# A change to a kernel

A Trainium2 kernel in Tile for eight cores. Each change is traced through the code before it is run; then its result is given, and at the end why.

## The inputs

From the reference program:

~~~python
D_MODEL = 1024
BATCH = 1
SEQ = 1024
DEPTH = 1
HEAD_DIM = 64
D_MIX = 2 * D_MODEL
A_HEADS = D_MIX // 4 // HEAD_DIM
A_WIDTH = A_HEADS * HEAD_DIM
A_PATTERNS = ((128, 1), (512, 4), (2048, 16))
B_WIDTH = D_MIX // 2
B_HEADS = B_WIDTH // HEAD_DIM
B_GROUPS = 2
B_STATE = 128
B_CONV = 4
B_CHUNK = 128
C_HEADS = D_MIX // 4 // HEAD_DIM
C_KV_HEADS = 2
C_REP = C_HEADS // C_KV_HEADS
C_WIDTH = C_HEADS * HEAD_DIM
C_KV_WIDTH = C_KV_HEADS * HEAD_DIM
C_WINDOW = 128
BAND_BLOCK = 128
NORM_EPS = 1e-6
A_COLS = 4 * A_WIDTH
B_CONV_CH = B_WIDTH + 2 * B_GROUPS * B_STATE
B_COLS = B_WIDTH + B_CONV_CH + B_HEADS
C_COLS = 2 * C_WIDTH + 2 * C_KV_WIDTH
IN_COLS = A_COLS + B_COLS + C_COLS
kernel_name = "hymba_dilated_ssd_sinkswa_trunk"
_drawn_inputs = setup_float32
def setup_float32(seed: int = 0) -> dict:
    key = jax.random.key(0)
    ks = jax.random.split(key, 16)
    f32 = jnp.float32
    x = jax.random.normal(ks[0], (BATCH, SEQ, D_MODEL), f32)
    c = jax.random.normal(ks[1], (BATCH, D_MODEL), f32)
    ada_w = jax.random.normal(ks[2], (DEPTH, D_MODEL, 3 * D_MODEL), f32) * (0.5 * D_MODEL ** -0.5)
    ada_b = jax.random.normal(ks[3], (DEPTH, 3 * D_MODEL), f32) * 0.02
    pre_norm_w = 1.0 + 0.02 * jax.random.normal(ks[4], (DEPTH, D_MODEL), f32)
    post_norm_w = 1.0 + 0.02 * jax.random.normal(ks[5], (DEPTH, D_MODEL), f32)
    w_in = jax.random.normal(ks[6], (DEPTH, D_MODEL, IN_COLS), f32) * D_MODEL ** -0.5
    conv_w = jax.random.normal(ks[7], (DEPTH, B_CONV, B_CONV_CH), f32) * B_CONV ** -0.5
    conv_b = 0.02 * jax.random.normal(ks[8], (DEPTH, B_CONV_CH), f32)
    dt0 = jnp.exp(jax.random.uniform(ks[9], (DEPTH, B_HEADS), f32,
                                     math.log(1e-3), math.log(1e-1)))
    dt_bias = dt0 + jnp.log(-jnp.expm1(-dt0))
    a_log = jnp.log(jax.random.uniform(ks[10], (DEPTH, B_HEADS), f32, 1.0, 16.0))
    d_skip = 1.0 + 0.02 * jax.random.normal(ks[11], (DEPTH, B_HEADS), f32)
    ssm_norm_w = 1.0 + 0.02 * jax.random.normal(ks[12], (DEPTH, B_WIDTH), f32)
    sinks = 0.5 * jax.random.normal(ks[13], (DEPTH, C_HEADS), f32)
    w_out = jax.random.normal(ks[14], (DEPTH, D_MIX, D_MODEL), f32) * D_MIX ** -0.5
    return {"x": x, "c": c, "ada_w": ada_w, "ada_b": ada_b, "pre_norm_w": pre_norm_w,
            "post_norm_w": post_norm_w, "w_in": w_in, "conv_w": conv_w, "conv_b": conv_b,
            "dt_bias": dt_bias, "a_log": a_log, "d_skip": d_skip, "ssm_norm_w": ssm_norm_w,
            "sinks": sinks, "w_out": w_out}
def setup_float32(seed=0):
    import zlib
    import numpy as np
    out = dict(_drawn_inputs(seed))
    spreads = {}
    factors = {'pre_norm_w': 6.903,
     'post_norm_w': 22.452,
     'conv_b': 64.0,
     'd_skip': 200.0,
     'ssm_norm_w': 200.0,
     'sinks': 200.0}
    for name, (base, spread) in spreads.items():
        noise = np.random.default_rng([zlib.crc32(name.encode()), seed]).standard_normal(out[name].shape)
        drawn = base * np.exp(spread * noise) if base else spread * noise
        out[name] = __import__('jax').numpy.asarray(drawn.astype(out[name].dtype))
    for name, factor in factors.items():
        out[name] = (out[name] * factor).astype(out[name].dtype)
    return out
def setup_inputs():
    return {k: jnp.asarray(v).astype(jnp.bfloat16) for k, v in setup_float32(0).items()}
~~~

## The kernel

This version passes the check below.

~~~python
import math
import ml_dtypes
import numpy as np
import concourse.bass as bass
import concourse.tile as tile
from concourse import mybir
from concourse.libnrt import PhysicalAddress
from concourse.replica_groups import get_dma_mask_from_physical, logical_to_physical_core_id
ACT = mybir.ActivationFunctionType
ALU = mybir.AluOpType
AX = mybir.AxisListType
BF = mybir.dt.bfloat16
F32 = mybir.dt.float32
ET = mybir.EngineType
AXES = ("core_a", "core_b", "hbm")
GROUPS = [list(range(8))]
LN2 = math.log(2.0)
NEG = -1e30
EPS = 1e-6
CA, CZB, CX, CDT, CQ = 0, 2048, 3072, 4608, 4624
def input_shard_spec():
    return {"ada_w": (None, None, AXES), "ada_b": (None, AXES)}
def _consts():
    p = np.arange(128)[:, None]
    f = np.arange(128)[None, :]
    ident = (p == f).astype(np.float32)
    mb = []
    for delta in range(7, -1, -1):
        d = 128 * delta + p - f
        c = (
            ((d >= 0) & (d <= 128)).astype(int)
            + ((d >= 0) & (d % 4 == 0) & (d <= 512)).astype(int)
            + ((d >= 0) & (d % 16 == 0)).astype(int)
        )
        mb.append(np.where(c > 0, np.log2(np.maximum(c, 1)), NEG))
    u = (p > f).astype(np.float32)
    v = (p <= f).astype(np.float32)
    cbm = 0.25 * (p <= f)
    e0 = np.broadcast_to(p == 0, (128, 128)).astype(np.float32)
    ones = np.ones((128, 128), np.float32)
    main = np.concatenate([ident, u, v, cbm, e0, ones], 1)
    mask = np.concatenate(mb, 1)
    cm = np.full((8, 128, 256), NEG, np.float32)
    cm[:, :, 128:] = np.where(f <= p, 0.0, NEG)
    cm[1:, :, :128] = np.where(f >= p, 0.0, NEG)
    rm = np.zeros((8, 24), np.float32)
    for r in range(8):
        rm[r, :r] = 1.0
        rm[r, 8 : 8 + r] = 0.25
        rm[r, 16] = float(r > 0)
    bf = ml_dtypes.bfloat16
    return main.astype(bf), mask.astype(bf), cm.astype(bf), rm
def kernel(tc, ins, outs):
    nc = tc.nc
    x, c, w_in, w_out = ins["x"], ins["c"], ins["w_in"], ins["w_out"]
    out = outs[0]
    te, ve, sc, gp, sy = nc.tensor, nc.vector, nc.scalar, nc.gpsimd, nc.sync
    main_np, mask_np, cm_np, rm_np = _consts()
    d_main = nc.inline_tensor(main_np, name="k_main")
    d_mask = nc.inline_tensor(mask_np, name="k_mask")
    d_cm = nc.inline_tensor(cm_np, name="k_cm")
    d_rm = nc.inline_tensor(rm_np, name="k_rm")
    W = w_in[0]
    with (
        tc.sbuf_pool(name="sb", bufs=1) as sb,
        tc.sbuf_pool(name="wk", bufs=2) as wk,
        tc.psum_pool(name="ps", bufs=2) as ps,
        tc.manual_schedule(engines={ET.PE, ET.SP}),
    ):
        def psS(dt=F32):
            return ps.tile([128, 1024 if dt == F32 else 2048], dt, name="psS", tag="S")
        def psT():
            return ps.tile([128, 1024], BF, name="psT", tag="T")
        def psM():
            return ps.tile([128, 512], F32, name="psM", tag="M")
        def after(d, *insts):
            for i in insts:
                tc.add_manual_dep(d.ins, getattr(i, "ins", i).name, mybir.DependencyInfo(mybir.DependencyClass.Sync, mybir.DependencyReason.DATA), reason="queue order")
        front = tc.manual_schedule(engines={ET.DVE, ET.Activation, ET.Pool})
        front.__enter__()
        crow = sb.tile([1, 1024], BF, name="crow", tag="xd")
        sy.dma_start(crow[:], c[:, :])
        ada = sb.tile([128, 8, 384], BF, name="ada", tag="ada")
        ada_v = ins["ada_w"][0].rearrange("(k p) n -> p k n", p=128)
        for i in range(4):
            sy.dma_start(ada[:, 2 * i : 2 * i + 2, :], ada_v[:, 2 * i : 2 * i + 2, :])
        oneb = sb.tile([1, 128], BF, name="oneb")
        ve.memset(oneb[:], 1.0)
        one = sb.tile([1, 128], F32, name="one")
        ve.memset(one[:], 1.0)
        mhalf = sb.tile([128, 8], F32, name="mhalf")
        ve.memset(mhalf[:], -0.5)
        ssq = sb.tile([128, 2], F32, name="ssq")
        ve.memset(ssq[:], 1.0)
        epsc = sb.tile([128, 1], F32, name="epsc")
        ve.memset(epsc[:], EPS)
        warm = sb.tile([1, 1], F32, name="warm")
        sc.activation(warm[:], one[:, 0:1], ACT.Tanh)
        pa = sc.partition_id()
        xo = sb.tile([128, 1024], BF, name="xo")
        sc.dma_start(xo[:], x[0, bass.ds(pa * 128, 128), :])
        xh = sb.tile([3, 1024], BF, name="xh", tag="xde")
        sc.dma_start(xh[:], x[0].rearrange("(b p) n -> b p n", p=128)[bass.ds((pa + 7) % 8, 1), 125:128, :].rearrange("b p n -> (b p) n"))
        kmain = sb.tile([128, 768], BF, name="kmain")
        ident, U, V = kmain[:, 0:128], kmain[:, 128:256], kmain[:, 256:384]
        CBM, E0, ONES = kmain[:, 384:512], kmain[:, 512:640], kmain[:, 640:768]
        adab = sb.tile([1, 384], BF, name="adab")
        sy.dma_start(adab[:], ins["ada_b"][:, :])
        rows = sb.tile([56, 128], BF, name="rows")
        sy.dma_start(rows[0:8, :], ins["pre_norm_w"][0].rearrange("(a b) -> a b", b=128))
        sy.dma_start(rows[8:56, :], ins["conv_w"][0].rearrange("t (k p) -> (t k) p", p=128))
        sy.dma_start(kmain[:], d_main[:, :])
        wx = sb.tile([128, 8, 1552], BF, name="wx", tag="wx")
        def wload(t, lo, hi, col):
            return sy.dma_start(t[:, :, lo:hi], W[:, col : col + hi - lo].rearrange("(k p) n -> p k n", p=128))
        wload(wx, 1152, 1552, CX + 1152)
        pid = sy.partition_id()
        rm = sb.tile([128, 24], F32, name="rm")
        sy.dma_start(rm[:], d_rm[bass.ds(pid, 1), :].rearrange("a b -> (a b)").partition_broadcast(128))
        bc16 = sb.tile([128, 3, 16], BF, name="bc16")
        for j, n in enumerate(("dt_bias", "a_log", "d_skip")):
            sy.dma_start(bc16[:, j, :], ins[n][0].partition_broadcast(128))
        cps = psM()
        for k in range(8):
            te.matmul(cps[:, k : k + 1], crow[:, 128 * k : 128 * k + 128], oneb[:, 0:1], start=True, stop=True)
        cth = sb.tile([128, 8], F32, name="cth")
        sc.activation(cth[:], cps[:, 0:8], ACT.Tanh, scale=0.5)
        sc.activation(warm[:], one[:, 0:1], ACT.Sqrt)
        rstd = sb.tile([128, 2], F32, name="rstd")
        xn = sb.tile([128, 1024], BF, name="xn", tag="xn")
        xhn = sb.tile([3, 1024], BF, name="xhn", tag="xdt")
        for j, n, src, dst in ((0, 128, xo, xn), (1, 3, xh, xhn)):
            junk = wk.tile([128, 1024], BF, name="junk", tag="pA")
            sc.activation(junk[0:n, :], src[:], ACT.Square, scale=1.0 / 32, accum_out=ssq[0:n, j : j + 1])
            sc.activation(ssq[0:n, j : j + 1], ssq[0:n, j : j + 1], ACT.Sqrt, bias=epsc[0:n, :])
        sc.activation(warm[:], ssq[0:1, 0:1], ACT.Tanh)
        cact = sb.tile([128, 8], BF, name="cact")
        ve.scalar_tensor_tensor(cact[:], cth[:], 1.0, cps[:, 0:8], ALU.add, ALU.mult)
        mps = psM()
        for k in range(8):
            te.matmul(mps[0:1, 0:384], cact[:, k : k + 1], ada[:, k, :], start=k == 0, stop=k == 7)
        mrow = sb.tile([1, 384], BF, name="mrow")
        mrow_i = ve.scalar_tensor_tensor(mrow[:], mps[0:1, 0:384], 0.5, adab[:], ALU.mult, ALU.add)
        arow = sb.tile([1, 8, 384], BF, name="arow", tag="VDD")
        with tc.collective(replica_groups=GROUPS, shared_outs=[arow[:]], sems=1) as cl:
            inc = cl.remote_dma_broadcast_einops(arow[:], mrow[:], remote_sem=cl.sems[0], repeat="R p f -> S p R f")
            arow_send = cl.last_trigger
            cl.wait_inc(cl.sems[0], inc, acquire=[arow[:]])
        aflat = arow[:].rearrange("p r f -> p (r f)")
        ve.reciprocal(rstd[:, 0:1], ssq[:, 0:1])
        ve.tensor_scalar(xn[:], xo[:], rstd[:, 0:1], None, ALU.mult)
        t0 = psM()
        t0b = t0[:].bitcast(BF)
        te.transpose(t0b[:, 0:56], rows[:, :], ident[0:56, 0:56])
        cw = sb.tile([128, 56], BF, name="cw")
        ve.tensor_copy(cw[:], t0b[:, 0:56])
        ve.reciprocal(rstd[0:3, 1:2], ssq[0:3, 1:2])
        ve.tensor_scalar(xhn[:], xh[:], rstd[0:3, 1:2], None, ALU.mult)
        xT = [psT(), psT()]
        for k in range(8):
            te.transpose(xT[k // 4][:, 128 * (k % 4) : 128 * (k % 4) + 128], xn[:, 128 * k : 128 * k + 128], ident)
        xhT = psS(BF)
        for k in range(8):
            te.transpose(xhT[:, 4 * k : 4 * k + 3], xhn[:, 128 * k : 128 * k + 128], ident[0:3, 0:3])
        mc = psM()
        for k in range(16):
            te.matmul(mc[:, k : k + 1], aflat[:, 128 * k : 128 * k + 128], oneb[:, 0:1], start=True, stop=True)
        modc = sb.tile([128, 16], F32, name="modc")
        ve.tensor_copy(modc[:], mc[:, 0:16])
        gcol = sb.tile([128, 8], F32, name="gcol")
        ve.scalar_tensor_tensor(gcol[:], modc[:, 8:16], 1.0, cw[:, 0:8], ALU.add, ALU.mult)
        hO = sb.tile([128, 8, 132], BF, name="hO")
        hw = lambda k: hO[:, k, 4:132]
        hh = sb.tile([128, 8, 3], F32, name="hh")
        b3 = lambda t: t.unsqueeze(2).to_broadcast([128, 8, 3])
        halo = (
            lambda: ve.tensor_tensor(hh[:], xhT[:, 0:32].rearrange("p (k n) -> p k n", n=4)[:, :, 0:3], b3(gcol[:]), ALU.mult),
            lambda: ve.tensor_tensor(hh[:], hh[:], b3(modc[:, 0:8]), ALU.add),
            lambda: ve.tensor_scalar(hO[:, :, 1:4], hh[:], rm[:, 16:17], None, ALU.mult),
            lambda: None,
        )
        for k in range(4):
            sc.activation(hw(k), xT[0][:, 128 * k : 128 * k + 128], ACT.Identity, bias=modc[:, k : k + 1], scale=gcol[:, k : k + 1])
            ve.tensor_scalar(hw(4 + k), xT[1][:, 128 * k : 128 * k + 128], gcol[:, 4 + k : 5 + k], modc[:, 4 + k : 5 + k], ALU.mult, ALU.add)
            halo[k]()
        hown = sb.tile([128, 8, 128], BF, name="hown")
        hcopies = [ve.tensor_copy(hown[:, 4 * i : 4 * i + 4, :], hO[:, 4 * i : 4 * i + 4, 4:132]) for i in (1, 0)]
        diag = sb.tile([128, 48, 128], BF, name="diag", tag="diag")
        def mkdiag(j):
            return gp.affine_select(
                diag[:, 12 * j : 12 * j + 12, :],
                cw[:, 8 + 12 * j : 20 + 12 * j].unsqueeze(2).to_broadcast([128, 12, 128]),
                [[0, 12], [-1, 128]],
                ALU.is_equal,
                0.0,
                base=0,
                channel_multiplier=1,
            )
        mkdiag(0)
        mkdiag(1)
        hT = sb.tile([128, 8, 1024], BF, name="hT", tag="hT")
        with tc.collective(replica_groups=GROUPS, shared_outs=[hT[:]], sems=1) as cl:
            inc = cl.remote_dma_broadcast_einops(hT[:], hown[:].rearrange("p k t -> p (k t)"), remote_sem=cl.sems[0], repeat="R p f -> S p R f")
            hT_send = cl.last_trigger
            cl.wait_inc(cl.sems[0], inc, acquire=[hT[:]])
        hv = hT[:].rearrange("p r (k t) -> p r k t", k=8)
        KORD = (4, 0, 5, 1, 6, 2, 7, 3)
        front.__exit__(None, None, None)
        def order(d, i):
            tc.add_manual_dep(d.ins, getattr(i, "ins", i).name, mybir.DependencyInfo(mybir.DependencyClass.NoSync, mybir.DependencyReason.DATA), reason="queue order")
            return d
        for j in (2, 3):
            order(mkdiag(j), hT_send)
        brow = sb.tile([128, 1536], BF, name="brow")
        gp.memset(brow[:], 0.0)
        d = wload(wx, 768, 1152, CX + 768)
        after(d, mrow_i)
        sy.dma_start(brow[0:1, :], ins["conv_b"][:, :])
        wload(wx, 0, 384, CX)
        wload(wx, 384, 768, CX + 384)
        wqk = sb.tile([128, 8, 128], BF, name="wqk", tag="wqk")
        wvz = sb.tile([128, 8, 128], BF, name="wvz")
        for t, j, base in ((wqk, 0, 0), (wqk, 64, 512), (wvz, 0, 1024), (wvz, 64, 1536)):
            d = sy.dma_start(
                t[:, :, j : j + 64],
                W[:, bass.ds(pid * 64 + base, 64)].rearrange("(k p) n -> p k n", p=128),
            )
        kmask = sb.tile([128, 1024], BF, name="kmask")
        d = sy.dma_start(kmask[:], d_mask[:, :])
        after(d, hT_send)
        cmk = sb.tile([128, 256], BF, name="cmk")
        sy.dma_start(cmk[:], d_cm[bass.ds(pid, 1), :, :].rearrange("a p f -> p (a f)"))
        pwb = sb.tile([128, 1024], BF, name="pwb")
        sy.dma_start(pwb[:], ins["post_norm_w"][0].partition_broadcast(128))
        sink = sb.tile([128, 8], BF, name="sink")
        sy.dma_start(sink[:], ins["sinks"][0].partition_broadcast(128))
        wc = sb.tile([128, 8, 1280], BF, name="wc", tag="wc")
        wload(wc, 0, 512, CQ)
        wload(wc, 1024, 1280, CQ + 1024)
        gate = sb.tile([128, 1024], F32, name="gate")
        def gate_mm():
            tg = psS()
            for h in range(2):
                te.matmul(tg[:, 512 * h : 512 * h + 512], oneb[:], aflat[:, 2048 + 512 * h : 2560 + 512 * h], start=True, stop=True)
            sc.copy(gate[:], tg[:])
            order(gp.tensor_tensor(gate[:], gate[:], pwb[:], ALU.mult), hT_send)
        QT = sb.tile([128, 1024], BF, name="QT")
        KT = sb.tile([128, 1024], BF, name="KT")
        gp.memset(QT[64:128, :], 0.0)
        gp.memset(KT[64:128, :], 0.0)
        VA = sb.tile([128, 8, 65], BF, name="VA")
        gp.memset(VA[:, :, 64:65], 2.0)
        szA = sb.tile([128, 8, 64], BF, name="szA")
        yA = sb.tile([128, 8, 64], BF, name="yA")
        def A_qk(hf):
            t = psM()
            for k in range(8):
                te.matmul(t[:], wqk[:, k, :], hv[:, 4 * hf : 4 * hf + 4, k, :], start=k == 0, stop=k == 7)
            s = slice(512 * hf, 512 * hf + 512)
            sc.activation(QT[0:64, s], t[0:64, :], ACT.Copy, scale=0.125 / LN2)
            ve.tensor_copy(KT[0:64, s], t[64:128, :])
        def A_vz(hf):
            t = psM()
            for b in range(4):
                for k in range(8):
                    te.matmul(t[:, 128 * b : 128 * b + 128], hv[:, 4 * hf + b, k, :], wvz[:, k, :], start=k == 0, stop=k == 7)
                if b < 3:
                    yield
            tv = t[:].rearrange("p (b n) -> p b n", b=4)
            ve.tensor_copy(VA[:, 4 * hf : 4 * hf + 4, 0:64], tv[:, :, 0:64])
            th = wk.tile([128, 4, 64], F32, name="thA")
            sc.activation(th[:], tv[:, :, 64:128], ACT.Tanh, scale=0.5)
            ve.scalar_tensor_tensor(szA[:, 4 * hf : 4 * hf + 4, :], th[:], 1.0, tv[:, :, 64:128], ALU.add, ALU.mult)
        pv = ve.partition_id()
        hP = sb.tile([128, 8, 128], BF, name="hP")
        def C_prev():
            ve.tensor_copy(hP[:].unsqueeze(1), hv[:, bass.ds((pv + 7) % 8, 1), :, :])
        td = psM()
        for k in KORD:
            te.matmul(td[:, 0:16], hw(k), wx[:, k, 1536:1552], start=k == 4, stop=k == 3)
        du = sb.tile([128, 16], F32, name="du")
        ve.tensor_tensor(du[:], td[:, 0:16], bc16[:, 0, :], ALU.add)
        dn = sb.tile([128, 16], F32, name="dn")
        ve.scalar_tensor_tensor(dn[:], du[:], -1.0, du[:], ALU.mult, ALU.max)
        de = sb.tile([128, 16], F32, name="de")
        sc.activation(de[:], dn[:], ACT.Exp, scale=-1.0)
        dl = sb.tile([128, 16], F32, name="dl")
        sc.activation(dl[:], de[:], ACT.Ln, bias=1.0)
        sc.activation(warm[:], dl[0:1, 0:1], ACT.Tanh)
        dt = sb.tile([128, 16], F32, name="dt")
        ve.scalar_tensor_tensor(dt[:], du[:], 0.0, dl[:], ALU.max, ALU.add)
        av = sb.tile([128, 16], F32, name="av")
        sc.activation(av[:], bc16[:, 1, :], ACT.Exp)
        dta = sb.tile([128, 16], F32, name="dta")
        ve.scalar_tensor_tensor(dta[:], dt[:], -1.0, av[:], ALU.mult, ALU.mult)
        dhi = sb.tile([128, 16], BF, name="dhi")
        ve.tensor_copy(dhi[:], dta[:])
        dlo = sb.tile([128, 16], BF, name="dlo")
        ve.tensor_tensor(dlo[:], dta[:], dhi[:], ALU.subtract)
        dth = sb.tile([128, 16], F32, name="dth")
        ve.tensor_scalar(dth[:], dt[:], 0.5, None, ALU.mult)
        ecs = sb.tile([128, 48], F32, name="ecs")
        ecq = sb.tile([128, 16], F32, name="ecq")
        st = sb.tile([128, 8, 132], BF, name="st", tag="st")
        st32 = st[:].bitcast(F32)
        def B_cum():
            tcs = psM()
            for j, m in enumerate((V, U, ONES)):
                te.matmul(tcs[:, 16 * j : 16 * j + 16], m, dhi[:], start=True, stop=False)
                te.matmul(tcs[:, 16 * j : 16 * j + 16], m, dlo[:], start=False, stop=True)
            sc.activation(ecs[:], tcs[:, 0:48], ACT.Exp)
            order(gp.tensor_scalar(ecq[:], ecs[:, 0:16], 0.25, 0.0, ALU.mult, ALU.add), hT_send)
            order(gp.tensor_copy(st32[:, :, 64:66], ecs[:, 32:48].rearrange("p (s h) -> p s h", h=2)), hT_send)
        xb = sb.tile([128, 12, 132], BF, name="xb")
        xs2 = sb.tile([128, 12, 128], BF, name="xs2")
        def xbc_proj(j):
            t = psM()
            for b in range(3):
                m = 3 * j + b
                for k in KORD:
                    te.matmul(t[:, 131 * b : 131 * b + 131], wx[:, k, 128 * m : 128 * m + 128], hO[:, k, 1:132], start=k == 4, stop=k == 3)
            dst = xb[:, 3 * j : 3 * j + 3, 0:131]
            src = t[:, 0:393].rearrange("p (b n) -> p b n", b=3)
            if j % 2:
                ve.tensor_copy(dst, src)
            else:
                sc.copy(dst, src)
        def conv(j):
            t = psM()
            for b in range(4):
                m = 4 * j + b
                o = t[:, 128 * b : 128 * b + 128]
                te.matmul(o, brow[:, 128 * m : 128 * m + 128], E0, start=True, stop=False)
                for tap in range(4):
                    te.matmul(o, diag[:, 12 * tap + m, :], xb[:, m, tap : tap + 128], start=False, stop=tap == 3)
            th = wk.tile([128, 512], F32, name="thB")
            sc.activation(th[:], t[:], ACT.Tanh, scale=0.5)
            ve.scalar_tensor_tensor(
                xs2[:, 4 * j : 4 * j + 4, :].rearrange("p b n -> p (b n)"), th[:], 1.0, t[:], ALU.add, ALU.mult
            )
        xtok = sb.tile([128, 1024], BF, name="xtok", tag="xtok")
        btok = sb.tile([128, 256], BF, name="btok")
        xdt = sb.tile([128, 1024], BF, name="xdt", tag="xdt")
        xde = sb.tile([128, 1024], BF, name="xde", tag="xde")
        xd = sb.tile([128, 1024], BF, name="xd", tag="xd")
        sr = sb.tile([128, 8, 132], BF, name="sr")
        sr32 = sr[:].bitcast(F32)
        Hf = sb.tile([128, 8, 128], F32, name="Hf")
        gp.memset(Hf[:, 0, :], 0.0)
        hb = sb.tile([128, 8, 128], BF, name="hb")
        hin = sb.tile([128, 8, 128], BF, name="hin")
        bc = lambda col: col.unsqueeze(2).to_broadcast([128, 16, 64])
        v3 = lambda t: t[:].rearrange("p (h d) -> p h d", h=16)
        def states():
            tb = psT()
            for g in range(2):
                te.transpose(tb[:, 128 * g : 128 * g + 128], xs2[:, 8 + g, :], ident)
            sc.copy(btok[:], tb[:, 0:256])
            tx = psT()
            for b in range(8):
                te.transpose(tx[:, 128 * b : 128 * b + 128], xs2[:, b, :], ident)
            sc.copy(xtok[:], tx[:])
            ve.tensor_tensor(v3(xdt), v3(tx), bc(dth[:]), ALU.mult)
            ve.tensor_tensor(v3(xde), v3(xdt), bc(ecs[:, 16:32]), ALU.mult)
            dsk = sb.tile([128, 16], F32, name="dsk")
            ve.tensor_scalar(dsk[:], bc16[:, 2, :], 0.5, None, ALU.mult)
            gp.tensor_tensor(v3(xd), v3(xtok), bc(dsk[:]), ALU.mult)
        def states_mm():
            for g in range(2):
                t = psM()
                te.matmul(t[:], btok[:, 128 * g : 128 * g + 128], xde[:, 512 * g : 512 * g + 512], start=True, stop=True)
                dst, src = st[:, 4 * g : 4 * g + 4, 0:128], t[:].rearrange("p (s n) -> p s n", s=4)
                (ve.tensor_copy if g else sc.copy)(dst, src)
            with tc.collective(replica_groups=GROUPS, shared_outs=[sr[:]], sems=1) as cl:
                inc = cl.remote_dma_broadcast_einops(sr[:], st[:], remote_sem=cl.sems[0], rearrange="R p S f -> S p R f")
                cl.wait_inc(cl.sems[0], inc, acquire=[sr[:]])
        def states_scan():
            hh4 = lambda t: t.rearrange("p (h d) -> p h d", h=2)
            gp.tensor_copy(Hf[:, 1, :], sr[:, 0, 0:128])
            for r in range(1, 7):
                gp.tensor_tensor(hh4(Hf[:, r + 1, :]), hh4(Hf[:, r, :]), sr32[:, r, 64:66].unsqueeze(2).to_broadcast([128, 2, 64]), ALU.mult)
                gp.tensor_tensor(Hf[:, r + 1, :], Hf[:, r + 1, :], sr[:, r, 0:128], ALU.add)
            gp.tensor_copy(hb[:], Hf[:])
            with tc.collective(replica_groups=GROUPS, shared_outs=[hin[:]], sems=1) as cl:
                inc = cl.remote_dma_broadcast_einops(hin[:], hb[:], remote_sem=cl.sems[0], rearrange="R p S f -> S p R f")
                cl.wait_inc(cl.sems[0], inc, acquire=[hin[:]])
        Ablk = {}
        TASK = {7: (7,), 6: (6, 0), 5: (5, 1), 4: (4, 2), 3: (3,)}
        def spans(n):
            o = 0
            for i in TASK[n]:
                yield i, o, 128 * (i + 1)
                o += 128 * (i + 1)
        def A_s(q):
            t = psS()
            s = wk.tile([128, 1024], F32, name="sA")
            mx = wk.tile([128, 2], F32, name="mxA")
            p = wk.tile([128, 1024], BF, name="pA", tag="pA")
            for j, (i, o, n) in enumerate(spans(q)):
                for c0 in range(0, n, 512):
                    m = min(512, n - c0)
                    te.matmul(t[:, o + c0 : o + c0 + m], QT[:, 128 * i : 128 * i + 128], KT[:, c0 : c0 + m], start=True, stop=True)
            for j, (i, o, n) in enumerate(spans(q)):
                ve.tensor_tensor_reduce(s[:, o : o + n], t[:, o : o + n], kmask[:, 1024 - n :], -LN2, 3e38, ALU.add, ALU.min, mx[:, j : j + 1])
                sc.activation(p[:, o : o + n], s[:, o : o + n], ACT.Exp, bias=mx[:, j : j + 1], scale=-1.0)
            Ablk[q] = p
        def A_t(q):
            p = Ablk[q]
            t = psT()
            w = sum(n for _, _, n in spans(q))
            for j in range(w // 128):
                te.transpose(t[:, 128 * j : 128 * j + 128], p[:, 128 * j : 128 * j + 128], ident)
            pt = wk.tile([128, 1024], BF, name="ptA", tag="tmR", bufs=3)
            if q % 2:
                ve.tensor_copy(pt[:, 0:w], t[:, 0:w])
            else:
                sc.copy(pt[:, 0:w], t[:, 0:w])
            Ablk[q] = pt
        def A_pv(q):
            pt = Ablk[q]
            t = psM()
            r = wk.tile([128, 2], F32, name="rA")
            nj = len(TASK[q])
            for j, (i, o, n) in enumerate(spans(q)):
                for b in range(i + 1):
                    te.matmul(t[:, 65 * j : 65 * j + 65], pt[:, o + 128 * b : o + 128 * b + 128], VA[:, b, :], start=b == 0, stop=b == i)
            tv = t[:, 0 : 65 * nj].rearrange("p (j n) -> p j n", j=nj)
            ve.reciprocal(r[:, 0:nj].unsqueeze(2), tv[:, :, 64:65])
            for j, i in enumerate(TASK[q]):
                ve.scalar_tensor_tensor(yA[:, i, :], tv[:, j, 0:64], r[:, j : j + 1], szA[:, i, :], ALU.mult, ALU.mult)
        yAll = sb.tile([128, 8, 64], BF, name="yAll")
        def A_send():
            with tc.collective(replica_groups=GROUPS, shared_outs=[yAll[:]], sems=1) as cl:
                inc = cl.remote_dma_broadcast_einops(yAll[:], yA[:], remote_sem=cl.sems[0], rearrange="R p S f -> S p R f")
                cl.wait_inc(cl.sems[0], inc, acquire=[yAll[:]])
        qc = sb.tile([128, 512], BF, name="qc")
        kc = sb.tile([128, 4, 256], BF, name="kc")
        gp.memset(kc[:], 0.0)
        vc = sb.tile([128, 2, 128], BF, name="vc")
        szC = sb.tile([128, 512], BF, name="szC")
        sC = sb.tile([128, 8, 256], F32, name="sC", tag="ada")
        ppC = sb.tile([128, 2, 2048], BF, name="ppC", tag="diag")
        pC = ppC[:, 0].rearrange("p (h n) -> p h n", h=8)
        ptC = ppC[:, 1].rearrange("p (h n) -> p h n", h=16)
        nmC = sb.tile([128, 8], F32, name="nmC")
        lC = sb.tile([128, 8], F32, name="lC")
        yC = sb.tile([128, 512], BF, name="yC")
        def C_q():
            t = psM()
            for b in range(4):
                for k in range(8):
                    te.matmul(t[:, 128 * b : 128 * b + 128], wc[:, k, 128 * b : 128 * b + 128], hw(k), start=k == 0, stop=k == 7)
                if b < 3:
                    yield
            sc.activation(qc[:], t[:], ACT.Copy, scale=0.125)
        def C_kv():
            t = psM()
            for k in range(8):
                te.matmul(t[:, 0:128], wc[:, k, 1024:1152], hP[:, k, :], start=k == 0, stop=k == 7)
            yield
            for k in range(8):
                te.matmul(t[:, 128:256], wc[:, k, 1024:1152], hw(k), start=k == 0, stop=k == 7)
            for kv in range(2):
                for a in range(2):
                    src = t[64 * kv : 64 * kv + 64, 0:256]
                    dst = kc[64 * a : 64 * a + 64, 2 * kv + a, :]
                    (ve.tensor_copy if a else sc.copy)(dst, src)
            yield
            t = psM()
            for b in range(2):
                for k in range(8):
                    te.matmul(t[:, 128 * b : 128 * b + 128], hw(k) if b else hP[:, k, :], wc[:, k, 1152:1280], start=k == 0, stop=k == 7)
                if b == 0:
                    yield
            ve.tensor_copy(vc[:].rearrange("p b n -> p (b n)"), t[:, 0:256])
        def C_z():
            t = psM()
            for k in range(8):
                te.matmul(t[:], hw(k), wc[:, k, 512:1024], start=k == 0, stop=k == 7)
                if k % 2 and k < 7:
                    yield
            th = wk.tile([128, 512], F32, name="thB")
            sc.activation(th[:], t[:], ACT.Tanh, scale=0.5)
            ve.scalar_tensor_tensor(szC[:], th[:], 1.0, t[:], ALU.add, ALU.mult)
        def C_s(q):
            t = psS()
            for j in range(4):
                h = 4 * q + j
                te.matmul(t[:, 256 * j : 256 * j + 256], qc[:, 128 * (h // 2) : 128 * (h // 2) + 128], kc[:, 2 * q + h % 2, :], start=True, stop=True)
            for j in range(4):
                h = 4 * q + j
                ve.tensor_tensor_reduce(sC[:, h, :], t[:, 256 * j : 256 * j + 256], cmk[:], -1.0, 3e38, ALU.add, ALU.min, nmC[:, h : h + 1])
            s4 = slice(4 * q, 4 * q + 4)
            ve.scalar_tensor_tensor(nmC[:, s4], sink[:, s4], -1.0, nmC[:, s4], ALU.mult, ALU.min)
            for j in range(4):
                h = 4 * q + j
                sc.activation(pC[:, h, :], sC[:, h, :], ACT.Exp, bias=nmC[:, h : h + 1], scale=-1.0, accum_out=lC[:, h : h + 1])
        def C_t(q):
            t = psT()
            for j in range(4):
                for b in range(2):
                    te.transpose(t[:, 128 * (2 * j + b) : 128 * (2 * j + b) + 128], pC[:, 4 * q + j, 128 * b : 128 * b + 128], ident)
            dst = ptC[:, 8 * q : 8 * q + 8, :].rearrange("p b n -> p (b n)")
            (ve.tensor_copy if q else sc.copy)(dst, t[:])
        def C_pv():
            t = psM()
            for h in range(8):
                for b in range(2):
                    te.matmul(t[:, 64 * h : 64 * h + 64], ptC[:, 2 * h + b, :], vc[:, b, 64 * (h // 4) : 64 * (h // 4) + 64], start=b == 0, stop=b == 1)
            es = sb.tile([128, 8], F32, name="esC")
            ve.tensor_tensor(es[:], sink[:], nmC[:], ALU.add)
            sc.activation(es[:], es[:], ACT.Exp)
            ve.tensor_tensor(lC[:], lC[:], es[:], ALU.add)
            rl = sb.tile([128, 8], F32, name="rlC")
            ve.reciprocal(rl[:], lC[:])
            o = sb.tile([128, 512], BF, name="oC")
            ve.scalar_tensor_tensor(
                o[:].rearrange("p (h d) -> p h d", h=8), t[:].rearrange("p (h d) -> p h d", h=8), 0.5,
                rl[:].unsqueeze(2).to_broadcast([128, 8, 64]), ALU.mult, ALU.mult,
            )
            ve.tensor_tensor(yC[:], o[:], szC[:], ALU.mult)
        szB = sb.tile([128, 1024], BF, name="szB")
        def B_z(g):
            t = psM()
            for k in range(8):
                te.matmul(t[:], hw(k), wz[:, k, 512 * g : 512 * g + 512], start=k == 0, stop=k == 7)
                if k % 2 and k < 7:
                    yield
            th = wk.tile([128, 512], F32, name="thB")
            sc.activation(th[:], t[:], ACT.Tanh, scale=0.5)
            ve.scalar_tensor_tensor(szB[:, 512 * g : 512 * g + 512], th[:], 1.0, t[:], ALU.add, ALU.mult)
        VDD = sb.tile([128, 3, 16, 128], BF, name="VDD", tag="VDD")
        VDh, VDl, dec = VDD[:, 0], VDD[:, 1], VDD[:, 2]
        cbm = sb.tile([128, 2, 128], BF, name="cbm")
        def B_vd():
            d32 = sb.tile([128, 2, 16], F32, name="d32")
            ve.tensor_copy(d32[:, 0, :], dhi[:])
            ve.tensor_copy(d32[:, 1, :], dlo[:])
            for h in range(16):
                ve.tensor_scalar(VDh[:, h, :], V, d32[:, 0, h : h + 1], None, ALU.mult)
                order(gp.tensor_scalar(VDl[:, h, :], V, d32[:, 1, h : h + 1], 1.0, ALU.mult, ALU.mult), hT_send)
        def B_seg(g):
            t = psS()
            for q in range(2):
                hs = slice(8 * g + 4 * q, 8 * g + 4 * q + 4)
                o = t[:, 512 * q : 512 * q + 512]
                te.matmul(o, U, VDh[:, hs, :].rearrange("p h l -> p (h l)"), start=True, stop=False)
                te.matmul(o, U, VDl[:, hs, :].rearrange("p h l -> p (h l)"), start=False, stop=True)
            sc.activation(dec[:, 8 * g : 8 * g + 8, :].rearrange("p h l -> p (h l)"), t[:], ACT.Exp)
        def B_cb():
            t = psM()
            for g in range(2):
                te.matmul(t[:, 128 * g : 128 * g + 128], xs2[:, 8 + g, :], xs2[:, 10 + g, :], start=True, stop=True)
            ve.tensor_tensor(cbm[:], t[:, 0:256].rearrange("p (g l) -> p g l", g=2), CBM.unsqueeze(1).to_broadcast([128, 2, 128]), ALU.mult)
            for g in range(2):
                d = dec[:, 8 * g : 8 * g + 8, :]
                ve.tensor_tensor(d, d, cbm[:, g : g + 1, :].to_broadcast([128, 8, 128]), ALU.mult)
        yB = sb.tile([128, 1024], BF, name="yB", tag="xtok")
        hflat = hin[:].rearrange("p r n -> p (r n)")
        t1 = sb.tile([128, 1024], F32, name="t1", tag="t1")
        sq = sb.tile([128, 2], F32, name="sqB")
        rb = sb.tile([128, 2], F32, name="rB")
        def B_mm(g):
            t = psS()
            to, td_ = t[:, 0:512], t[:, 512:1024]
            s = slice(512 * g, 512 * g + 512)
            te.matmul(td_, ident, xd[:, s], start=True, stop=False, skip_group_check=True)
            for h in range(8 * g, 8 * g + 8):
                o = 64 * (h % 8)
                te.matmul(td_[:, o : o + 64], dec[:, h, :], xdt[:, 64 * h : 64 * h + 64], start=False, stop=h % 8 == 7, skip_group_check=True)
            te.matmul(to, xs2[:, 10 + g, :], hflat[:, s], start=True, stop=True, skip_group_check=True)
            return to, td_
        def B_gate1(g, to, td_):
            s = slice(512 * g, 512 * g + 512)
            ve.tensor_tensor(
                t1[:, s].rearrange("p (h d) -> p h d", h=8), to.rearrange("p (h d) -> p h d", h=8),
                ecq[:, 8 * g : 8 * g + 8].unsqueeze(2).to_broadcast([128, 8, 64]), ALU.mult,
            )
            ve.tensor_tensor(t1[:, s], t1[:, s], td_, ALU.add)
            ve.tensor_tensor(t1[:, s], t1[:, s], szB[:, s], ALU.mult)
            jk = wk.tile([128, 512], F32, name="thB")
            sc.activation(jk[:], t1[:, s], ACT.Square, scale=512**-0.5, accum_out=sq[:, g : g + 1])
            gp.tensor_scalar(sq[:, g : g + 1], sq[:, g : g + 1], 4 * EPS, 0.0, ALU.add, ALU.add)
            gp.tensor_tensor(rb[:, g : g + 1], sq[:, g : g + 1], mhalf[:, 0:1], ALU.pow)
        def B_gate2(g):
            s = slice(512 * g, 512 * g + 512)
            ve.scalar_tensor_tensor(yB[:, s], t1[:, s], rb[:, g : g + 1], nwb[:, s], ALU.mult, ALU.mult)
        xbc_proj(3)
        xbc_proj(2)
        gate_mm()
        B_vd()
        B_cum()
        xbc_proj(0)
        conv(2)
        xbc_proj(1)
        conv(0)
        B_seg(0)
        conv(1)
        B_seg(1)
        B_cb()
        A_qk(0)
        states()
        A_qk(1)
        C_prev()
        wz = sb.tile([128, 8, 1024], BF, name="wz", tag="wx")
        nwb = sb.tile([128, 1024], BF, name="nwb")
        wload(wc, 512, 1024, CQ + 512)
        wload(wz, 0, 512, CZB)
        wload(wz, 512, 1024, CZB + 512)
        sy.dma_start(nwb[:], ins["ssm_norm_w"][0].partition_broadcast(128))
        def fillers():
            for g in (A_vz(0), A_vz(1), C_q(), C_kv(), C_z(), B_z(0), B_z(1)):
                yield from g
                yield
        filler = fillers()
        def fill(n):
            for _ in range(n):
                next(filler, None)
        def run(prog):
            for w in prog.split():
                o, n = w[0], int(w[1:] or 1)
                {"f": fill, "S": A_s, "T": A_t, "P": A_pv, "c": C_s, "t": C_t}[o](n)
        fill(2)
        run("S7 f2")
        states_mm()
        run("f1 S6 f2")
        states_scan()
        run("T7 f1 S5 f2 T6 f1 P7 f1 S4 f1 T5 f1 P6 f2 c0 f1 T4 P5 f1 S3 f1 c1 P4 f1 T3 f1 t0 f1 P3")
        A_send()
        run("f1 t1 f2")
        C_pv()
        run("f40")
        wo_a = sb.tile([128, 8, 1024], BF, name="wo_a", tag="wc")
        wo_b = sb.tile([128, 8, 1024], BF, name="wo_b", tag="hT")
        wo = lambda k: (wo_a if k < 8 else wo_b)[:, k % 8, :]
        wo_v = w_out[0].rearrange("(k p) n -> p k n", p=128)
        for i in (3, 2, 0, 1):
            sy.dma_start((wo_a if i < 2 else wo_b)[:, 4 * (i % 2) : 4 * (i % 2) + 4, :], wo_v[:, 4 * i : 4 * i + 4, :])
        yT = sb.tile([128, 16, 128], BF, name="yT", tag="xn")
        def y_t(src, k0, n, cp):
            t = psT()
            for b in range(n):
                te.transpose(t[:, 128 * b : 128 * b + 128], src[:, 128 * b : 128 * b + 128], ident)
            cp(yT[:, k0 : k0 + n, :].rearrange("p k n -> p (k n)"), t[:, 0 : 128 * n])
        def y_o(k0, n, first=False, last=False):
            ks = range(k0, k0 + n)
            for k, h in [(k, h) for h in range(2) for k in ks] if last else [(k, h) for k in ks for h in range(2)]:
                te.matmul(po[h], yT[:, k, :], wo(k)[:, 512 * h : 512 * h + 512], start=first and k == k0, stop=last and k == k0 + n - 1, skip_group_check=True)
        tail = tc.manual_schedule(engines={ET.DVE, ET.Activation, ET.Pool})
        tail.__enter__()
        bm = [B_mm(0)]
        y_t(yC[:], 12, 4, sc.copy)
        B_gate1(0, *bm[0])
        y_t(yAll[:].rearrange("p r f -> p (r f)"), 0, 4, sc.copy)
        bm.append(B_mm(1))
        po = [psM()[:], psM()[:]]
        y_o(12, 4, first=True)
        B_gate1(1, *bm[1])
        B_gate2(0)
        y_o(0, 3)
        y_t(yB[:, 0:512], 4, 4, sc.copy)
        B_gate2(1)
        y_o(3, 1)
        y_o(4, 3)
        y_t(yB[:, 512:1024], 8, 4, ve.tensor_copy)
        y_o(7, 1)
        y_o(8, 4, last=True)
        s2 = sb.tile([128, 2], F32, name="s2")
        s1 = sb.tile([128, 1], F32, name="s1")
        ro = sb.tile([128, 1], F32, name="ro")
        fin = sb.tile([128, 1024], F32, name="fin", tag="t1")
        for h in range(2):
            s = slice(512 * h, 512 * h + 512)
            jk = wk.tile([128, 512], F32, name="thB")
            sc.activation(jk[:], po[h], ACT.Square, scale=1.0 / 32, accum_out=s2[:, h : h + 1])
            if h == 0:
                ve.tensor_scalar(s1[:], s2[:, 0:1], EPS, None, ALU.add)
            else:
                gp.tensor_tensor(s1[:], s2[:, 1:2], s1[:], ALU.add)
                gp.tensor_tensor(ro[:], s1[:], mhalf[:, 0:1], ALU.pow)
            ve.tensor_tensor(fin[:, s], po[h], gate[:, s], ALU.mult)
        ob = sb.tile([128, 4, 256], BF, name="ob", tag="st")
        for h in range(4):
            s = slice(256 * h, 256 * h + 256)
            ve.scalar_tensor_tensor(ob[:, h, :], fin[:, s], ro[:], xo[:, s], ALU.mult, ALU.add)
            if h % 2:
                sc.dma_start(out[0, 0:128, 256 * h - 256 : 256 * h + 256], ob[:, h - 1 : h + 1, :].rearrange("p h n -> p (h n)"))
        tail.__exit__(None, None, None)
        oall = sb.tile([128, 4, 8, 256], BF, name="oall", tag="wx")
        ov = out[0].rearrange("(r p) (h n) -> p h r n", p=128, h=4)
        with tc.collective(replica_groups=GROUPS, shared_outs=[oall[:]], sems=4) as cl:
            for arm in tc.SwitchCoreId([ET.Pool, ET.SP]):
                me, base = arm.logical % 8, arm.logical - arm.logical % 8
                root = PhysicalAddress.from_phys(logical_to_physical_core_id(base % 128, arm.node_id_4), node_id=arm.node_id_4)
                if me:
                    for h in range(4):
                        cl.remote_dma(
                            oall[:, h, me, :], ob[:, h, :], remote_sem=cl.sems[h], pid=root.pnc, routing_id=root.rid,
                            dma_engine_mask=get_dma_mask_from_physical(arm.pa.phys, root.phys),
                        )
                else:
                    cl.wait_entry_barrier(synchronizes=[oall[:]])
                    for h in range(4):
                        n = 0
                        for r in range(1, 8):
                            p = logical_to_physical_core_id((base + r) % 128, arm.node_id_4)
                            n += bin(get_dma_mask_from_physical(p, root.phys)).count("1")
                        cl.wait_inc(cl.sems[h], n, acquire=[oall[:, h]])
                        sy.dma_start(ov[:, h, 1:8, :], oall[:, h, 1:8, :])
~~~

## The check

Each version is built for the chip and then run in the instruction-level simulator with its race detector on. The run must end, and the outputs must be finite and agree with the reference within bounds. A version can fail by a data race, a semaphore race, a deadlock, NaN or inf, wrong values, a read of memory that it has not written, or a refusal by the build. The simulator fills memory that was never written with NaN and refuses most reads of bytes that still belong to an earlier tile. Tile gives a tile its slot at its first write; tiles of one tag take their slots in the order in which the code first writes them, while other ready work may be reordered; a deadlock over slots is found when the kernel is built.

## Change 1, to the kernel above

~~~diff
--- before.py
+++ after.py
@@ -221,13 +221,14 @@
         wqk = sb.tile([128, 8, 128], BF, name="wqk", tag="wqk")
         wvz = sb.tile([128, 8, 128], BF, name="wvz")
         for t, j, base in ((wqk, 0, 0), (wqk, 64, 512), (wvz, 0, 1024), (wvz, 64, 1536)):
+            if t is wvz and j == 0:
+                kmask = sb.tile([128, 1024], BF, name="kmask")
+                d = sy.dma_start(kmask[:], d_mask[:, :])
+                after(d, hT_send)
             d = sy.dma_start(
                 t[:, :, j : j + 64],
                 W[:, bass.ds(pid * 64 + base, 64)].rearrange("(k p) n -> p k n", p=128),
             )
-        kmask = sb.tile([128, 1024], BF, name="kmask")
-        d = sy.dma_start(kmask[:], d_mask[:, :])
-        after(d, hT_send)
         cmk = sb.tile([128, 256], BF, name="cmk")
         sy.dma_start(cmk[:], d_cm[bass.ds(pid, 1), :, :].rearrange("a p f -> p (a f)"))
         pwb = sb.tile([128, 1024], BF, name="pwb")
@@ -276,8 +277,14 @@
         def C_prev():
             ve.tensor_copy(hP[:].unsqueeze(1), hv[:, bass.ds((pv + 7) % 8, 1), :, :])
         td = psM()
+        warmps = psS()
+        def spin(n):
+            for _ in range(n):
+                te.matmul(warmps[:, 0:128], ident, ONES, start=True, stop=True)
+        spin(8)
         for k in KORD:
             te.matmul(td[:, 0:16], hw(k), wx[:, k, 1536:1552], start=k == 4, stop=k == 3)
+            spin(1)
         du = sb.tile([128, 16], F32, name="du")
         ve.tensor_tensor(du[:], td[:, 0:16], bc16[:, 0, :], ALU.add)
         dn = sb.tile([128, 16], F32, name="dn")
@@ -366,10 +373,12 @@
             ve.tensor_scalar(dsk[:], bc16[:, 2, :], 0.5, None, ALU.mult)
             gp.tensor_tensor(v3(xd), v3(xtok), bc(dsk[:]), ALU.mult)
         def states_mm():
+            t = psS()
             for g in range(2):
-                t = psM()
-                te.matmul(t[:], btok[:, 128 * g : 128 * g + 128], xde[:, 512 * g : 512 * g + 512], start=True, stop=True)
-                dst, src = st[:, 4 * g : 4 * g + 4, 0:128], t[:].rearrange("p (s n) -> p s n", s=4)
+                s = slice(512 * g, 512 * g + 512)
+                te.matmul(t[:, s], btok[:, 128 * g : 128 * g + 128], xde[:, s], start=True, stop=True)
+            for g in range(2):
+                dst, src = st[:, 4 * g : 4 * g + 4, 0:128], t[:, 512 * g : 512 * g + 512].rearrange("p (s n) -> p s n", s=4)
                 (ve.tensor_copy if g else sc.copy)(dst, src)
             with tc.collective(replica_groups=GROUPS, shared_outs=[sr[:]], sems=1) as cl:
                 inc = cl.remote_dma_broadcast_einops(sr[:], st[:], remote_sem=cl.sems[0], rearrange="R p S f -> S p R f")
@@ -434,7 +443,7 @@
                 inc = cl.remote_dma_broadcast_einops(yAll[:], yA[:], remote_sem=cl.sems[0], rearrange="R p S f -> S p R f")
                 cl.wait_inc(cl.sems[0], inc, acquire=[yAll[:]])
         qc = sb.tile([128, 512], BF, name="qc")
-        kc = sb.tile([128, 4, 256], BF, name="kc")
+        kc = sb.tile([128, 2, 256], BF, name="kc")
         gp.memset(kc[:], 0.0)
         vc = sb.tile([128, 2, 128], BF, name="vc")
         szC = sb.tile([128, 512], BF, name="szC")
@@ -449,7 +458,7 @@
             t = psM()
             for b in range(4):
                 for k in range(8):
-                    te.matmul(t[:, 128 * b : 128 * b + 128], wc[:, k, 128 * b : 128 * b + 128], hw(k), start=k == 0, stop=k == 7)
+                    te.matmul(t[:, 128 * b : 128 * b + 128], wc[:, k, 0:512].rearrange("p (a b d) -> p b a d", a=2, b=4)[:, b], hw(k), start=k == 0, stop=k == 7)
                 if b < 3:
                     yield
             sc.activation(qc[:], t[:], ACT.Copy, scale=0.125)
@@ -461,10 +470,7 @@
             for k in range(8):
                 te.matmul(t[:, 128:256], wc[:, k, 1024:1152], hw(k), start=k == 0, stop=k == 7)
             for kv in range(2):
-                for a in range(2):
-                    src = t[64 * kv : 64 * kv + 64, 0:256]
-                    dst = kc[64 * a : 64 * a + 64, 2 * kv + a, :]
-                    (ve.tensor_copy if a else sc.copy)(dst, src)
+                ve.tensor_copy(kc[64 * kv : 64 * kv + 64, kv, :], t[64 * kv : 64 * kv + 64, 0:256])
             yield
             t = psM()
             for b in range(2):
@@ -486,7 +492,7 @@
             t = psS()
             for j in range(4):
                 h = 4 * q + j
-                te.matmul(t[:, 256 * j : 256 * j + 256], qc[:, 128 * (h // 2) : 128 * (h // 2) + 128], kc[:, 2 * q + h % 2, :], start=True, stop=True)
+                te.matmul(t[:, 256 * j : 256 * j + 256], qc[:, 128 * j : 128 * j + 128], kc[:, q, :], start=True, stop=True)
             for j in range(4):
                 h = 4 * q + j
                 ve.tensor_tensor_reduce(sC[:, h, :], t[:, 256 * j : 256 * j + 256], cmk[:], -1.0, 3e38, ALU.add, ALU.min, nmC[:, h : h + 1])
@@ -503,7 +509,7 @@
             dst = ptC[:, 8 * q : 8 * q + 8, :].rearrange("p b n -> p (b n)")
             (ve.tensor_copy if q else sc.copy)(dst, t[:])
         def C_pv():
-            t = psM()
+            t = psS()[:, 0:512]
             for h in range(8):
                 for b in range(2):
                     te.matmul(t[:, 64 * h : 64 * h + 64], ptC[:, 2 * h + b, :], vc[:, b, 64 * (h // 4) : 64 * (h // 4) + 64], start=b == 0, stop=b == 1)
@@ -515,7 +521,7 @@
             ve.reciprocal(rl[:], lC[:])
             o = sb.tile([128, 512], BF, name="oC")
             ve.scalar_tensor_tensor(
-                o[:].rearrange("p (h d) -> p h d", h=8), t[:].rearrange("p (h d) -> p h d", h=8), 0.5,
+                o[:].rearrange("p (h d) -> p h d", h=8), t.rearrange("p (h d) -> p h d", h=8), 0.5,
                 rl[:].unsqueeze(2).to_broadcast([128, 8, 64]), ALU.mult, ALU.mult,
             )
             ve.tensor_tensor(yC[:], o[:], szC[:], ALU.mult)
@@ -625,18 +631,16 @@
         states_mm()
         run("f1 S6 f2")
         states_scan()
-        run("T7 f1 S5 f2 T6 f1 P7 f1 S4 f1 T5 f1 P6 f2 c0 f1 T4 P5 f1 S3 f1 c1 P4 f1 T3 f1 t0 f1 P3")
+        run("T7 f1 S5 f2 T6 f1 P7 f1 S4 f1 T5 f1 P6 f1 S3 f1 T4 f1 P5 f1 c0 T3 f1 P4 f1 P3")
         A_send()
-        run("f1 t1 f2")
-        C_pv()
-        run("f40")
-        wo_a = sb.tile([128, 8, 1024], BF, name="wo_a", tag="wc")
+        yT = sb.tile([128, 16, 128], BF, name="yT", tag="xn")
+        wo_v = w_out[0].rearrange("(k p) n -> p k n", p=128)
+        wo_a = sb.tile([128, 4, 1024], BF, name="wo_a")
         wo_b = sb.tile([128, 8, 1024], BF, name="wo_b", tag="hT")
-        wo = lambda k: (wo_a if k < 8 else wo_b)[:, k % 8, :]
-        wo_v = w_out[0].rearrange("(k p) n -> p k n", p=128)
-        for i in (3, 2, 0, 1):
-            sy.dma_start((wo_a if i < 2 else wo_b)[:, 4 * (i % 2) : 4 * (i % 2) + 4, :], wo_v[:, 4 * i : 4 * i + 4, :])
-        yT = sb.tile([128, 16, 128], BF, name="yT", tag="xn")
+        wo_c = sb.tile([128, 4, 1024], BF, name="wo_c", tag="wc")
+        wo = lambda k: wo_a[:, k] if k < 4 else wo_c[:, k - 12] if k > 11 else wo_b[:, k - 4]
+        for t, k in ((wo_a[:], 0), (wo_b[:, 0:4, :], 4), (wo_b[:, 4:8, :], 8), (wo_c[:], 12)):
+            sy.dma_start(t, wo_v[:, k : k + 4, :])
         def y_t(src, k0, n, cp):
             t = psT()
             for b in range(n):
@@ -646,24 +650,25 @@
             ks = range(k0, k0 + n)
             for k, h in [(k, h) for h in range(2) for k in ks] if last else [(k, h) for k in ks for h in range(2)]:
                 te.matmul(po[h], yT[:, k, :], wo(k)[:, 512 * h : 512 * h + 512], start=first and k == k0, stop=last and k == k0 + n - 1, skip_group_check=True)
+        run("f1 c1 f3 t0 f4")
+        bm = [B_mm(0)]
+        B_gate1(0, *bm[0])
+        run("t1")
+        bm.append(B_mm(1))
+        B_gate1(1, *bm[1])
+        B_gate2(0)
+        po = [psM()[:], psM()[:]]
+        y_t(yAll[:].rearrange("p r f -> p (r f)"), 0, 4, sc.copy)
+        C_pv()
+        y_o(0, 4, first=True)
+        B_gate2(1)
+        y_t(yB[:, 0:512], 4, 4, sc.copy)
+        y_o(4, 4)
         tail = tc.manual_schedule(engines={ET.DVE, ET.Activation, ET.Pool})
         tail.__enter__()
-        bm = [B_mm(0)]
         y_t(yC[:], 12, 4, sc.copy)
-        B_gate1(0, *bm[0])
-        y_t(yAll[:].rearrange("p r f -> p (r f)"), 0, 4, sc.copy)
-        bm.append(B_mm(1))
-        po = [psM()[:], psM()[:]]
-        y_o(12, 4, first=True)
-        B_gate1(1, *bm[1])
-        B_gate2(0)
-        y_o(0, 3)
-        y_t(yB[:, 0:512], 4, 4, sc.copy)
-        B_gate2(1)
-        y_o(3, 1)
-        y_o(4, 3)
         y_t(yB[:, 512:1024], 8, 4, ve.tensor_copy)
-        y_o(7, 1)
+        y_o(12, 4)
         y_o(8, 4, last=True)
         s2 = sb.tile([128, 2], F32, name="s2")
         s1 = sb.tile([128, 1], F32, name="s1")
~~~

### Trace

1. Hunks in order. (a) The `kmask` load moves between the `wqk` and `wvz` loads. (b) `warmps = psS()` and `spin` add PE matmuls around the `td` group. (c) `states_mm` uses one S tile instead of two M tiles. (d) `kc` shrinks to [128,2,256]. (e) `C_q` takes a strided stationary operand. (f) `C_kv` makes two DVE copies. (g) `C_s` indexes `qc` by j and `kc` by q. (h) `C_pv` moves to tag S. (i) The run string changes. (j) `wo_a` gets its own tag, `wo_b` covers k 4 to 11, `wo_c` sits on tag `wc`, and `yT` moves up. (k) The tail is reordered and much of it leaves the manual schedule of DVE, ACT and Pool.

2. `kmask`. `after(d, hT_send)` makes SP wait there before the two `wvz` loads. Does the send need a later SP load? It needs `hown`, whose inputs (`crow`, `xo`, `ada`, `adab`, `rows`, `kmain`) are loaded earlier. The first `kmask` reader is `A_s(7)`, much later. No cycle.

3. `spin`. `ident` and `ONES` are `kmain[:, 0:128]` and `kmain[:, 640:768]`, loaded in the front and already used by transposes. Each spin writes 128 fp32 columns with start and stop. Could it clear the bits of the open `td` group? The Trainium skill's PSUM page limits the clear to the bank written; `td` is in an M bank and `warmps` in an S slot. S is 2×4 KiB, T 2×2 KiB, M 2×2 KiB: 16 KiB, exactly eight banks. `warmps` is never read; its last access is the ninth call, so `B_seg(0)` can take that slot after `gate_mm` takes `xhT`'s.

4. `states_mm`. g=0 writes columns 0:512 and g=1 512:1024, one bank each, each its own group. ACT reads the first and DVE the second: different banks. The outputs are `st[:, 0:4, 0:128]` and `st[:, 4:8, 0:128]`; columns 128:132 still come from `B_cum`. Both are written before the send.

5. Head permutation. `"p (a b d) -> p b a d"` with a=2, b=4, d=64 reads column 256a+64b+d, head 4a+b. Block b of `qc` thus has head b on partitions 0 to 63 and head 4+b on 64 to 127. `kc[64*kv : 64*kv+64, kv, :]` holds KV head kv, and the other half is zero from `gp.memset(kc[:], 0.0)`. For q=0, j=0: head 0 against KV 0. For q=0, j=3: block 3, lower half, head 3. For q=1, j=3: upper half, head 7 against KV 1. `C_pv` uses `h // 4`, the same pairing, and `sink` and `sC` keep index h. The stationary operand has 128 columns in two runs of 64, partition step one row, so dim 0 alone names partitions. The copies start at partition 0 or 64 on both sides, with one PSUM input.

6. Filler count. Each generator takes four steps: A_vz(0) ends at 4, A_vz(1) 8, C_q 12, C_kv 16, C_z 20, B_z(0) 24, B_z(1) 28. Before the long string seven steps are done. Then T7 8, S5 10, T6 11, P7 12, S4 13, T5 14, P6 15, S3 16, T4 17, P5 18, c0 and T3 19, P4 20, P3. P7 needs `VA` complete at 8: yes. c0 needs `qc` at 12 and `kc` at 14: yes. After A_send: f1 21, c1, f3 24, t0, f4 28. So `szB` is complete before both `B_gate1` calls, with no filler left over.

7. M slots. C_z is open from 17 to 20 while P5 and P4 each want an M tile. Does P4 wait on C_z's slot, which closes only after P4 on PE? Slots come from a free pool, and P5's tile frees after its DVE reads, which need nothing later on PE. At `po`, B_z(1) has closed and no later `psM()` follows, so both slots serve `po`.

8. Other slots. `pA`: S5 follows T7, S4 follows T6, S3 follows T5, so two suffice. `tmR` has three: T4 follows P7, T3 follows P6. S at the end: c0, c1, B_mm(0), B_mm(1), C_pv; C_pv needs B_mm(0)'s reads in B_gate1(0), which need nothing later on PE. The T tiles are emptied by copies that wait on nothing later.

9. Output weights. k 0 to 3 reads `wo_a`, 4 to 11 `wo_b[:, k-4]`, 12 to 15 `wo_c[:, k-12]`; the loads are `wo_v` 0:4, 4:8, 8:12 and 12:16 into the same places. Is tag `wc` still read after `wo_c` is written? The last `wc` reader is C_z, step 20, before the loads. The `hT` readers (A_qk, A_vz, C_prev) are also earlier.

10. `po` groups. y_o(0,4,first) starts each half at k=0; then 4 to 7, 12 to 15, and 8 to 11 with stop at 11. All sixteen k once, one start per bank. `yT` 0:4 comes from `yAll` after A_send, 4:8 after B_gate2(0), 12:16 after C_pv, 8:12 after B_gate2(1). t0 and t1 precede C_pv.

11. Pool now orders the B_gate1 operations freely. They wait on B_mm, which precedes the `yAll` transposes on PE, so placing them before or after A_send's trigger makes no cycle.

12. Space. `wo_a` adds 8192 bytes and `kc` saves 1024. Bytes with 32-byte rounding: large shared tags wx 24832, wc 20480, hT 16384, VDD 12288, diag 12288, ada 8192, xn 4096, t1 4096, st 2112 give 104768. `wo_a` is 8192; `gate` and `Hf` 8192; the remaining `sb` tiles bring `sb` to 186976. `wk`: pA 4096, thA 2048, thB 4096, sA 8192, tmR 6144, mxA and rA 128, total 24704. The sum is 211680 against about 208 KiB. It fits by about 1,200 bytes, if the usable figure is that and nothing unseen takes space.

13. No fault has been found. The riskiest new access is the `wo_a` allocation, closed by the byte sum with a thin margin; next is the head regrouping, closed by `kc[:, q, :]` being zero on the other half. The forecast is a pass, with a space refusal as the main residual risk.

Verdict before the run: it passes the check (chance of passing: 82 in 100).

### Result

The version was refused by the build.

~~~text
AssertionError: matmul: the stationary operand (lhsT) lowers to [[10240, 128], [256, 2], [1, 64]], which must be a [K, M] pattern with exactly one free dimension (got 3 dims including the partition dim); slice or rearrange lhsT so its free dims merge (the compiler back end: "RHS AP can only have one free dimension")
~~~

## Trying a fix

The message refuses a stationary operand of three dims, [[10240, 128], [256, 2], [1, 64]]. A row of `wc` is 8 * 1280 = 10240 elements; 256 steps over `a`, and 64 is `d`. That is the operand `C_q` now takes through `"p (a b d) -> p b a d"`: two runs of 64 columns, 256 apart, which cannot merge. Step 5 saw the two runs but asked only about partitions. The changed matmul line in `C_q` set it off. A repair must give one contiguous run of 128 columns holding heads b and b+4. Placing each head there while loading `wc` supplies it, with the three-dim copies `wload` already makes, and keeps the matmul count and the smaller `kc`. Only `C_q` reads columns 0:512, and the other changed matmuls take single-run stationary operands.

~~~diff
--- before.py
+++ after.py
@@ -237,5 +237,7 @@
         sy.dma_start(sink[:], ins["sinks"][0].partition_broadcast(128))
         wc = sb.tile([128, 8, 1280], BF, name="wc", tag="wc")
-        wload(wc, 0, 512, CQ)
+        for h in range(8):
+            hc = 128 * (h % 4) + 64 * (h // 4)
+            wload(wc, hc, hc + 64, CQ + 64 * h)
         wload(wc, 1024, 1280, CQ + 1024)
         gate = sb.tile([128, 1024], F32, name="gate")
@@ -459,5 +461,5 @@
             for b in range(4):
                 for k in range(8):
-                    te.matmul(t[:, 128 * b : 128 * b + 128], wc[:, k, 0:512].rearrange("p (a b d) -> p b a d", a=2, b=4)[:, b], hw(k), start=k == 0, stop=k == 7)
+                    te.matmul(t[:, 128 * b : 128 * b + 128], wc[:, k, 128 * b : 128 * b + 128], hw(k), start=k == 0, stop=k == 7)
                 if b < 3:
                     yield
~~~

Head h lands at 128 * (h % 4) + 64 * (h // 4), so the eight loads fill columns 0:512 once and block b holds heads b and b+4, as `C_s` expects. The operand again has one free dimension. One load becomes eight, with shapes like the `wqk` loads, and no tile grows. The refusal came before slots were placed, so the thin SBUF margin of about 1,200 bytes and the reordered tail remain unproven. A pass is likelier than not. Chance of passing: 79 in 100.

The patched version passed the check.

The run confirms that loading each head to its place in `wc` makes the operand legal and that the regrouped heads still agree with the reference; it was a simulator run, not a chip run. The patch cures the fault for the check and keeps the two-plane `kc`. It gives up one wide load for eight of 64 columns. The forecast's "A repair must give one contiguous run of 128 columns" is stricter than the message, which asks only for exactly one free dimension; a contiguous run is one way to meet it. The forecast's "The refusal came before slots were placed" rests on no printed line. The SBUF space, doubtful in the forecast, sufficed.

## Why change 1 failed

The deciding rule comes from the message: a stationary operand is a [K, M] pattern with exactly one free dimension. With an inner step of 1, the two free dims of `lhsT` merge only where the outer step equals the inner run of 64; here the outer step is 256. Before the change, `C_q` took `wc[:, k, 128 * b : 128 * b + 128]`, adjacent columns with step 1, which kept the rule by itself.

On a chip. The build refuses this version, so no program exists and nothing reaches a chip.

The trace in hindsight. Step 5 went wrong. It saw the shape: "The stationary operand has 128 columns in two runs of 64, partition step one row, so dim 0 alone names partitions." That tests only the partition rule and then treats the operand as legal for a matmul. Whether the stationary side takes more than one free dimension was never asked. Every other stationary operand in the printed kernel is one contiguous run of columns, which should have marked this one as new in kind.

Step 13 called the head regrouping only the second risk and rested it on `kc[:, q, :]` being zero in the other half; that settles values, not legality. Its main residual risk, a space refusal, did not occur: the patched version keeps `wo_a` in its own tag and passes. The head pairing traced in step 5 holds: the patched version keeps it and agrees with the reference.

Step 3 has a slip that does not bear on the refusal: it says that `ident` and `ONES` are both already used by transposes. The transposes use only `ident`; the first use of `ONES` before the change is the later matmul in `B_cum`. Both are slices of `kmain`, which one load fills.

To carry over. When a change makes a matmul's stationary operand a rearranged or strided slice, write out its [step, count] pairs and check that the free dims merge into one; a correct partition step and the right column count do not settle it.
